# A change to a kernel

A Trainium2 kernel in raw Bass. Each change is traced through the code before it is run; then its result is given, and at the end why.

## The inputs

From the reference program:

~~~python
D_MODEL = 1024
BATCH = 1
SEQ = 256
DEPTH = 1
N_META = 16
BLOCK = 128
PAD_FRONT = BLOCK - N_META
N_HEADS = 8
QK_NOPE = 64
QK_ROPE = 32
V_DIM = 64
Q_LORA = 256
KV_LORA = 128
ROPE_THETA = 10000.0
ATTN_SCALE = (QK_NOPE + QK_ROPE) ** -0.5
ATTN_WIDTH = N_HEADS * V_DIM
CONV_DIM = 512
CONV_GROUPS = 8
CONV_W = 3
MIX_WIDTH = ATTN_WIDTH + CONV_DIM
IN_COLS = Q_LORA + KV_LORA + QK_ROPE + 3 * CONV_DIM
SPLITS = [Q_LORA, Q_LORA + KV_LORA, Q_LORA + KV_LORA + QK_ROPE,
          Q_LORA + KV_LORA + QK_ROPE + CONV_DIM, Q_LORA + KV_LORA + QK_ROPE + 2 * CONV_DIM]
N_GROUPS = 4
EXPERTS_PER_GROUP = 8
N_EXPERTS = N_GROUPS * EXPERTS_PER_GROUP
TOP_K = 2
D_FF = 256
EPS = 1e-6
NEG_INF = -1e30
POOL_WIDTH = 512
POOL_WINDOWS = (2, 4, 8, 16)
N_POOL_GROUPS = len(POOL_WINDOWS)
POOL_GROUP = POOL_WIDTH // N_POOL_GROUPS
N_Q_HEADS = 8
N_KV_HEADS = 2
HEAD_DIM = 64
Q_GROUP = N_Q_HEADS // N_KV_HEADS
Q_WIDTH = N_Q_HEADS * HEAD_DIM
KV_WIDTH = N_KV_HEADS * HEAD_DIM
def setup_inputs(seed=0):
    out = dict(first_inputs(seed))
    for name, value in second_inputs(seed + 1).items():
        if name != "x":
            out[name + "_2"] = value
    return out
def setup_inputs(seed=0):
    import zlib
    import numpy as np
    out = dict(_drawn_inputs(seed))
    spreads = {}
    factors = {'b_group_router': 4.423,
     'b_expert_router': 2.716,
     'norm_mix_2': 3.51,
     'pool_scale_2': 4.219,
     'sink_2': 64.0,
     'norm_ffn_2': 8.0}
    for name, (base, spread) in spreads.items():
        noise = np.random.default_rng([zlib.crc32(name.encode()), seed]).standard_normal(out[name].shape)
        drawn = base * np.exp(spread * noise) if base else spread * noise
        out[name] = __import__('jax').numpy.asarray(drawn.astype(out[name].dtype))
    for name, factor in factors.items():
        out[name] = (out[name] * factor).astype(out[name].dtype)
    return out
~~~

## The kernel

This version passes the check below. Parts that the changes do not touch are left out, as marked.

~~~python
from contextlib import ExitStack
import concourse.bass as bass
from concourse import mybir
F32 = mybir.dt.float32
F32R = mybir.dt.float32r
I32 = mybir.dt.int32
ALU = mybir.AluOpType
ACT = mybir.ActivationFunctionType
AX = mybir.AxisListType
P = 128
D = 1024
DT = D // P
TOK = 256
NT = TOK // P
# ... lines 15 to 26 left out
GROUPS, PER_GROUP, EXPERTS, FF = 4, 8, 32, 256
# ... lines 28 to 77 left out
V_GMIX = 0
V_GQ = V_GMIX + DT
# ... lines 80 to 82 left out
V_GCONV = V_GATT + CT
V_GFFN = V_GCONV + CT
V_GMIX2 = V_GFFN + DT
V_GFFN2 = V_GMIX2 + DT
V_PSC = V_GFFN2 + DT
# ... lines 88 to 98 left out
def two_blocks(nc, x, meta, consts, small, gains, positions, stream, out):
    ctx = ExitStack()
    with ctx:
# ... lines 102 to 107 left out
        h = sb("h", [P, NT, D])
        cst = sb("cst", [P, CN])
        vec = sb("vec", [P, VN])
        gain = sb("gain", [P, D])
# ... lines 112 to 120 left out
        xh = halved(single, NT, D)
        xl = halved(single[:, NT * D:2 * NT * D], NT, D)
        sel = halved(single[:, 2 * SLOT:], NT, PER_GROUP * CAP)
        selT = halved(single[:, 5 * SLOT // 2:], PAIRS, TOK)
        yh = single[:, 3 * SLOT:3 * SLOT + D]
        yl = single[:, 3 * SLOT + D:4 * SLOT]
# ... lines 127 to 152 left out
        xn = cut(NT + 1, D)
# ... lines 154 to 172 left out
        meta_raw = mrg.rearrange("p a b -> p (a b)")[0:META, 0:D]
# ... lines 174 to 177 left out
        gmix = work[:, cmix_at:cmix_at + NT * D].rearrange("p (a b) -> p a b", b=D)
        mix = work[:, cmix_at - NT * D:cmix_at].rearrange("p (a b) -> p a b", b=D)
# ... lines 180 to 182 left out
        mixb = xg.rearrange("p a b -> p (a b)").rearrange("p (a b) -> p a b", b=D)
        late = cst[:, C_DIST:C_QS]
        route = late.rearrange("p (a b) -> p a b", b=NT * EXPERTS)
# ... lines 186 to 198 left out
        xn2 = cut(NT, D)
        squares_at = top[0]
        at_hi, at_lo = cut(CT, TOK, dt=F32R), cut(CT, TOK, dt=F32R)
        squares = work[:, squares_at:squares_at + NT * D].rearrange("p (a b) -> p a b", b=D)
# ... lines 203 to 226 left out
        ssa, msa, rsa = scol(2), scol(2), scol(2)
        ssb, msb, rsb = scol(2), scol(2), scol(2)
        ssc, msc, rsc = scol(2), scol(2), scol(2)
        ssd, msd, rsd = scol(2), scol(2), scol(2)
        ssc2, msc2, ssd2, msd2 = scol(2), scol(2), scol(2), scol(2)
        sse, mse, rse = scol(2), scol(2), scol(2)
        ssf, msf, rsf = scol(2), scol(2), scol(2)
        ssf2, msf2 = ssc2, msc2
        sse2, mse2 = ssd2, msd2
        nsink = scol(HEADS)
        esink = scol(16)
        posf = scol(3)
        rs_sq, conv_scale = scol(3), scol(4)
        x_in, x1_in, out_st = sem("x_in"), sem("x1_in"), sem("out_st")
        const_in, const2_in, gain_in = sem("const_in"), sem("const2_in"), sem("gain_in")
        full = [sem(f"slot_full{i}") for i in range(SLOTS)]
        full2 = [sem(f"slot2_full{i}") for i in range(SLOTS)]
        used, split_used = sem("slots_used"), sem("split_used")
        names = """init ss_done rs_done xn_done turn_ps turn_act turn_dve z_ps z_sb rz_done zn_done kr_done
            conv_ps gc_sb conv_done convg_done mrg_high t3_ps c_sb kr_sb q_ps q_sb kn_ps kn_sb v_ps v_sb qr_done
            qt_ps qt_act qt_dve s_ps pad_done cu_done nm_done e_done p_done pt_ps pt_sb o_ps sq_done ssm_ps msm_done
            rsm_done mix_ps mix_done h1_done xh_done xl_done hst_ps hst_sb lg_ps route_a route_b route_c route_d
            chosen_done rank_ps rounds_done sgu_ps ssg_done hs_done cms_done gmix_done gmoe_done dve_step pool_step sin_in tab_done
            sel_done rank_step st_ps st_sb xg_ps xg_act xg_dve gu_ps sg_done ht_done ht_ps hid_done y_ps yh_done yl_done
            moe_done h2_done z2_ps z2_sb q2_ps q2_sb k2_ps k2_sb v2_ps v2_sb g_ps g_sb zpad_done dp_done
            yp_ps yp_sb s2_ps nm2_done e2_done p2_done pt2_ps pt2_sb o2_ps o2_sb sig_done br_ps br_sb
            mg_done h3_ps h3_done f_ps fsg_done fh_sum fh_high fh_done facc_ps whi_done wlo_done o2_low yp_low mg_sum mg_high att_low cm_ps cm_sb sqs_done h4_done hg_done y_done""".split()
        s = {n: sem(n) for n in names}
        def is_aside(n):
            return ASIDE_AT <= n < ASIDE_END or AGAIN_AT <= n < AGAIN_END
        def aside_number(n):
            return n - ASIDE_AT - 1 if n < ASIDE_END else n - AGAIN_AT
        def ring_number(n):
            return n if n < ASIDE_AT else n - ASIDE if n < AGAIN_AT else n - ASIDE - AGAIN
        def ring_entry(r):
            return r if r < ASIDE_AT else r + ASIDE if r + ASIDE < AGAIN_AT else r + ASIDE + AGAIN
        def home(n):
            if not is_aside(n):
                return ring[:, ring_number(n) % SLOTS, :]
            i = aside_number(n)
            if i < 0:
                return yields[:]
            if i in (5, 6):
# ... lines 270 to 287 left out
        def split_columns(k, half):
            return slice(half * D, 4 * ZA if k < 2 and half else (half + 1) * D)
# ... lines 290 to 292 left out
        def split_high_half(act, k, half):
# ... lines 294 to 299 left out
            act.activation(w_hi[k % HIGHS][:, a], ring[:, place, a], ACT.Copy).then_inc(s["whi_done"], 1)
        def split_low_half(dve, k, half):
# ... lines 302 to 304 left out
            dve.tensor_tensor(ring_r[:, place, a], ring[:, place, a], w_hi[k % HIGHS][:, a].bitcast(F32), ALU.subtract
# ... lines 306 to 330 left out
        def attention_out(act, hp):
            act.wait_ge(s["o_ps"], 4 * (hp + 1))
            act.activation(mrg_hi[:, hp, :], ps[:, 6 + hp % 2, 0:TOK], ACT.Copy, scale=vec[:, V_GATT + hp:V_GATT + hp + 1])
            act.activation(sq[:, hp, :], ps[:, 6 + hp % 2, 0:TOK], ACT.Square).then_inc(s["sq_done"], 1)
        def attention_low(dve, hp):
            dve.wait_ge(s["sq_done"], CT + hp + 1)
            dve.scalar_tensor_tensor(mrg_lo[:, hp, :], ps[:, 6 + hp % 2, 0:TOK], vec[:, V_GATT + hp:V_GATT + hp + 1],
                                     mrg_hi[:, hp, :].bitcast(F32), ALU.mult, ALU.subtract).then_inc(s["att_low"], 1)
        def attention2_out(act, hp):
            act.wait_ge(s["o2_ps"], 4 * (hp + 1))
            act.activation(at_hi[:, hp, :], ps[:, 6 + hp % 2, 0:TOK], ACT.Copy).then_inc(s["o2_sb"], 1)
        def attention2_low(dve, hp):
            dve.wait_ge(s["o2_sb"], hp + 1)
            dve.tensor_tensor(at_lo[:, hp, :], ps[:, 6 + hp % 2, 0:TOK], at_hi[:, hp, :].bitcast(F32), ALU.subtract
# ... lines 345 to 365 left out
        def _(sp):
            sp.dma_start(cst[:, 0:C_FIRST], consts[:, 0:C_FIRST]).then_inc(const_in, 16)
            sp.dma_start(h[:, 0, :], x[0:P, :]).then_inc(x_in, 16)
            sp.dma_start(h[:, 1, :], x[P:TOK, :]).then_inc(x1_in, 16)
            sp.dma_start(vec[:, 0:V_RB], small[:, 0:V_RB]).then_inc(const_in, 16)
            for n in range(2):
                sp.dma_start(ring[:, n, 0:4 * ZA], stream[n][:, 0:4 * ZA]).then_inc(full[n], 16)
            sp.dma_start(vec[:, V_RB:], small[:, V_RB:]).then_inc(const2_in, 16)
# ... lines 374 to 376 left out
            for n in order:
                if is_aside(n):
                    if n >= AGAIN_AT:
                        sp.wait_ge(used, aside[1] + n - AGAIN_AT + 1)
                    if n == aside[1]:
                        sp.wait_ge(s["o_ps"], 2 * HEADS)
                        sp.wait_ge(s["convg_done"], CT)
                    if n == aside[6]:
                        sp.wait_ge(s["mix_ps"], 2 * NT)
                    if n == aside[8]:
                        sp.wait_ge(s["h1_done"], 2 * NT)
                    sp.dma_start(home(n), stream[entry_at(n)]).then_inc(x1_in if n == aside[0] else full2[aside_number(n)], 16)
                    continue
                gone = ring_entry(ring_number(n) - SLOTS)
                if 0 <= gone < Q_SLOT:
                    sp.wait_ge(split_used, gone + 1)
                elif Q_SLOT + 2 <= gone < SPLIT1 + 2:
                    sp.wait_ge(split_used, gone - 2 + 1)
                elif gone >= 0:
                    sp.wait_ge(used, gone + 1)
                sp.dma_start(home(n), stream[entry_at(n)]).then_inc(full[ring_number(n) % SLOTS], 16)
            sp.wait_ge(s["rounds_done"], 1)
            rounds = sp.value_load(rounds_i[0:1, 0:1], min_val=1, max_val=ROUNDS)
            with sp.Fori(LOOPED, rounds * GROUPS) as it:
                g = sp.snap(it % GROUPS)
                for k in range(MOE_GROUP):
                    n = B1 + LOOPED * MOE_GROUP + k
                    sp.wait_ge(used, it * MOE_GROUP + (B1 + k - SLOTS + 1))
                    sp.dma_start(home(n), stream[bass.ds(g * MOE_GROUP + B1 + k, 1)].rearrange("a p f -> p (a f)")
                                 ).then_inc(full[ring_number(n) % SLOTS], 16)
            sp.dma_start(gain[:], gains[:, 1, :]).then_inc(gain_in, 16)
            for n in range(B2 + FFN_SLOTS):
                if n < SLOTS:
                    sp.wait_ge(used, rounds * (GROUPS * MOE_GROUP) + (B1 + n - SLOTS + 1))
                else:
                    sp.wait_ge(split_used, SPLIT1 + n - SLOTS + 1)
                sp.dma_start(ring[:, place2(n), :], stream[B1 + GROUPS * MOE_GROUP + n]
# ... lines 414 to 419 stand in the diff
            sp.wait_ge(out_st, 16 * 2 * NT)
        @block.scalar
        def _(act):
            act.dma_start(meta_raw, meta).then_inc(x_in, 16)
            act.dma_start(pos_i[:], positions).then_inc(const_in, 16)
            act.wait_ge(s["init"], 1)
            act.activation(conv_scale[:, 0:1], conv_scale[:, 0:1], ACT.Copy)
            act.wait_ge(const_in, 48)
            for t in range(DT):
                act.wait_ge(s["turn_ps"], t + 1)
                act.activation(x_hi[:, t, :], ps[:, t, 0:COLS], ACT.Copy,
                               scale=vec[:, V_GMIX + t:V_GMIX + t + 1]).then_inc(s["turn_act"], 1)
                if t % 4 == 3:
                    split_high_half(act, 0, t // 4)
            split_high(act, 1)
            act.wait_ge(x_in, 32)
            act.activation(xn[0:META, 0, :], meta_raw, ACT.Square, accum_out=ssx[0:META, 0:1])
            act.activation(xn[:, 1, :], h[:, 0, :], ACT.Square, accum_out=ssx[:, 1:2])
            act.wait_ge(x1_in, 16)
            act.activation(xn[:, 2, :], h[:, 1, :], ACT.Square, accum_out=ssx[:, 2:3]).then_inc(s["ss_done"], 1)
            split_high(act, 2)
            split_high(act, 3)
            act.wait_ge(s["rs_done"], 1)
            for i, m, _ in TILES:
                act.wait_ge(s["z_ps"], i + 1)
                rs = rsx[0:m, i:i + 1]
                act.activation(xn[0:m, i, 0:KVL], ps[0:m, i, QL:QL + KVL], ACT.Square, scale=rs, accum_out=ssz[0:m, i:i + 1])
                if i:
                    act.activation(xn[0:m, i, KVL:KVL + QL], ps[0:m, i, 0:QL], ACT.Square, scale=rs,
                                   accum_out=ssz[0:m, 2 + i:3 + i])
                q0 = 0 if i else QL
                act.activation(zt[0:m, i, q0:ZA], ps[0:m, i, q0:ZA], ACT.Copy, scale=rs).then_inc(s["z_sb"], 1)
            act.wait_ge(s["z_ps"], 4)
            act.activation(rs_row, ps[:, 6, 0:COLS], ACT.Copy).then_inc(s["z_sb"], 1)
# ... lines 454 to 458 left out
            def conv_gate(m):
# ... lines 460 to 462 left out
                act.activation(gct[:, m % 2, 0:TOK + 2], ps[:, conv_bank(m, 0), 0:TOK + 2], ACT.Copy).then_inc(s["gc_sb"], 1)
# ... lines 464 to 470 left out
            for f in range(QL // P):
                act.activation(cqT[:, f, :], ps[:, 1, f * TOK:(f + 1) * TOK], ACT.Copy,
                               scale=vec[:, V_GQ + f:V_GQ + f + 1]).then_inc(s["c_sb"], 1)
            act.wait_ge(s["t3_ps"], 2)
            act.activation(ckvT, ps[:, 2, 0:COLS], ACT.Copy, scale=vec[:, V_GKV:V_GKV + 1]).then_inc(s["c_sb"], 1)
            act.wait_ge(s["t3_ps"], 3)
            act.activation(kT[NOPE:QKD, :, :], ps[NOPE:QKD, 0, 0:COLS].unsqueeze(1).to_broadcast([ROPE, HEADS, COLS]),
                           ACT.Copy).then_inc(s["kr_sb"], 1)
# ... lines 479 to 481 left out
            for i in range(NT):
                act.wait_ge(s["q_ps"], i + 1)
                act.activation(qtok[:, i, :], two_banks(4 + 2 * i)[:, 0:HEADS * QKD], ACT.Copy).then_inc(s["q_sb"], 1)
            act.wait_ge(s["pad_done"], 1)
            for i, m in enumerate((P, P, META)):
                act.wait_ge(s["v_ps"], i + 1)
                act.activation(v1[0:m, i, :].rearrange("p (a j b) -> p a j b", j=3, b=VD)[:, :, 0:3:2, :],
                               ps[0:m, 4 + i, :].rearrange("p (a j b) -> p a j b", j=2, b=VD), ACT.Copy
                               ).then_inc(s["v_sb"], 1)
            for hp in range(0, HEADS // 2, 2):
                act.wait_ge(s["qt_ps"], hp + 1)
                act.activation(qT[0:QKD, 2 * hp:2 * hp + 2, :], ps[0:QKD, qt_bank(hp), :].rearrange("p (a b) -> p a b", b=TOK),
                               ACT.Copy).then_inc(s["qt_act"], 1)
            split_high(act, 7)
            def beside(u):
# ... lines 497 to 507 left out
                if u == 7:
                    act.wait_ge(s["conv_ps"], 3 * CT)
                    conv_square(3)
                    for m in range(CT):
                        act.activation(mrg_hi[:, CT + m, :], mrg[:, m, :], ACT.Copy,
                                       scale=vec[:, V_GCONV + m:V_GCONV + m + 1]).then_inc(s["mrg_high"], 1)
# ... lines 514 to 520 left out
            for u in range(2 * HEADS + 1):
                if u < 2 * HEADS:
                    nk = META + P if u % 2 == 0 else COLS
                    act.wait_ge(s["nm_done"], u + 1)
                    act.activation(pm1[:, u % 3, 0:nk], pm1[:, u % 3, 0:nk], ACT.Exp, bias=nmx[:, u:u + 1], scale=-1.0,
                                   accum_out=psum_[:, u:u + 1]).then_inc(s["e_done"], 1)
                if u:
# ... lines 528 to 532 left out
                    act.activation(pt1[:, w % 2, 0:full_k], ps[:, 3 + w % 2, 0:full_k], ACT.Copy)
                    act.activation(pt1[0:META, w % 2, full_k:full_k + P], ps[0:META, 3 + w % 2, full_k:full_k + P],
                                   ACT.Copy).then_inc(s["pt_sb"], 1)
                    if FILL <= w < FILL + 4 * NT and (w - FILL) % 2:
                        j = (w - FILL) // 2
                        act.wait_ge(s["cm_ps"], j + 1)
                        act.activation(cmix[:, j, :], ps[:, share_bank(j), :], ACT.Copy).then_inc(s["cm_sb"], 1)
                beside(u)
            attention_out(act, CT - 1)
            for i in range(NT):
                act.wait_ge(s["mix_done"], 2 * i + 2)
                act.activation(two_banks(2 * i), mix[:, i, :], ACT.Square, accum_out=ssa[:, i:i + 1]).then_inc(s["ss_done"], 1)
            for t in range(DT):
                act.wait_ge(s["turn_ps"], 8 + 2 * (t // 4 + 1))
                act.activation(tT[:, t, 0:P], ps[:, 4 + t // 4, (t % 4) * P:(t % 4 + 1) * P], ACT.Copy,
                               scale=vec[:, V_GFFN + t:V_GFFN + t + 1]).then_inc(s["turn_act"], 1)
            act.wait_ge(s["turn_act"], 8 + DT)
            for i in range(NT):
                act.wait_ge(s["h1_done"], 2 * i + 2)
                act.activation(two_banks(4 - 2 * i), h[:, i, :], ACT.Square, accum_out=ssb[:, i:i + 1]).then_inc(s["ss_done"], 1)
            for i in range(NT):
                act.wait_ge(s["rs_done"], 3 + i + 1)
                act.activation(xh[:, i, :], h[:, i, :], ACT.Copy, scale=rsb[:, i:i + 1]).then_inc(s["xh_done"], 1)
            act.wait_ge(s["route_a"], 1)
            act.activation(route[:, 1, 0:NT * GROUPS], route[:, 1, 0:NT * GROUPS], ACT.Exp).then_inc(s["route_b"], 1)
            act.wait_ge(s["route_c"], 1)
            act.activation(route[:, 12, 0:NT], route[:, 12, 0:NT], ACT.Exp).then_inc(s["route_d"], 1)
            def shared_silu():
                act.wait_ge(s["sgu_ps"], NT)
                for i in range(NT):
                    act.activation(sg_s[:, i, :], ps[:, 3, i * FF:(i + 1) * FF], ACT.Silu, scale=rsb[:, i:i + 1]
                                   ).then_inc(s["ssg_done"], 1)
            def column_half(n):
                return slice(n * 512, (n + 1) * 512)
            def sum_squares(n):
                for i in range(NT):
                    act.wait_ge(s["moe_done"], 1 + n * (i + 1))
                    act.activation(xn2[:, i, column_half(n)], ps[:, 2 * i + n, :], ACT.Square, accum_out=(ssc, ssc2)[n][:, i:i + 1]
                                   ).then_inc(s["ss_done"], 1)
            def moe_group(it, first=False, ending=False):
                for t in (0, 1, 4, 5):
                    act.wait_ge(s["xg_ps"], it * (DT // 2) + (t // 2 + 1))
                    act.activation(xg[:, t, :], ps[:, gather_bank(t), (t % 2) * TOK:(t % 2 + 1) * TOK], ACT.Copy,
                                   scale=vec[:, V_GFFN + t:V_GFFN + t + 1]).then_inc(s["xg_act"], 1)
                if first:
                    act.wait_ge(s["rounds_done"], 1)
                    shared_silu()
                for p in range(PAIRS):
# ... lines 581 to 583 left out
                    act.activation(hid, ps[:, 5, 0:FF].rearrange("p (a b) -> p a b", b=P), ACT.Copy
                                   ).then_inc(s["hid_done"], 1)
                    for n in range(2):
                        act.wait_ge(s["y_ps"], it * (2 * PAIRS) + (2 * p + n + 1))
                        act.activation(yh[:, n * 512:(n + 1) * 512], ps[:, 6 + n, :], ACT.Copy,
                                       scale=wsl[:, p:p + 1]).then_inc(s["yh_done"], 1)
# ... lines 590 to 597 left out
            def row_squares(i):
                for n, sums in enumerate((ssd, ssd2)):
                    act.wait_ge(s["h2_done"], 2 * i + n + 1)
                    act.activation(xn2[:, i, column_half(n)], h[:, i, column_half(n)], ACT.Square, accum_out=sums[:, i:i + 1]
# ... lines 602 to 607 left out
            for t in range(DT):
                act.wait_ge(s["turn_ps"], 16 + t + 1)
                act.activation(u_hi[:, t, :], ps[:, t, 0:TOK], ACT.Copy,
                               scale=vec[:, V_GMIX2 + t:V_GMIX2 + t + 1]).then_inc(s["turn_act"], 1)
# ... lines 612 to 616 left out
            act.activation(row2, ps[:, 7, 0:TOK], ACT.Copy).then_inc(s["z2_sb"], 1)
# ... lines 618 to 622 left out
            for c in range(2):
                rows = slice((1 - c) * HD, (2 - c) * HD)
                last = act.activation(k2T[rows, c + 1, :], ps[rows, 1, 0:TOK], ACT.Copy)
            last.then_inc(s["k2_sb"], 1)
            def values_out():
                act.wait_ge(s["v2_ps"], 1)
                for i in range(NT):
                    for j in (0, 2):
                        last = act.activation(v2[:, i, :].rearrange("p (a j b) -> p a j b", j=3, b=HD)[:, :, j, :],
                                              ps[:, 6, i * P:(i + 1) * P].rearrange("p (a b) -> p a b", b=HD), ACT.Copy,
                                              scale=rsd[:, i:i + 1])
                last.then_inc(s["v2_sb"], 1)
            for u in range(2 * HEADS + 1):
                if u < 2 * HEADS:
                    hd = u // 2
                    act.wait_ge(s["nm2_done"], u + 1)
                    act.activation(pm2[:, u % 3, :], pm2[:, u % 3, :], ACT.Exp, bias=nmx[:, u:u + 1], scale=-1.0,
                                   accum_out=psum_[:, u:u + 1])
                    act.activation(esink[:, u:u + 1], vec[:, V_SINK + hd:V_SINK + hd + 1], ACT.Exp,
                                   bias=nmx[:, u:u + 1]).then_inc(s["e2_done"], 1)
                if u:
                    w = u - 1
                    act.wait_ge(s["pt2_ps"], w + 1)
                    act.activation(pt2[:, w % 2, :], ps[:, 4 + w % 2, 0:TOK], ACT.Copy).then_inc(s["pt2_sb"], 1)
# ... lines 647 to 654 left out
            for m in range(4):
                act.wait_ge(s["yp_ps"], m + 1)
                act.activation(yp_hi[:, m, :], ps[:, (4, 5, 0, 1)[m], 0:TOK], ACT.Copy,
                               scale=vec[:, V_PSC + m:V_PSC + m + 1]).then_inc(s["yp_sb"], 1)
# ... lines 659 to 661 left out
            for m in range(DT):
# ... lines 663 to 665 left out
                act.activation(mg_hi[:, m, :], gate[:, m, 0:TOK], ACT.Copy).then_inc(s["mg_high"], 1)
            for n in range(19, B2 + 2):
                split_high(act, SPLIT1 + n)
            def row_squares3(i):
                for n, sums in enumerate((sse, sse2)):
                    act.wait_ge(s["h3_done"], 2 * i + n + 1)
                    act.activation(squares[:, i, column_half(n)], h[:, i, column_half(n)], ACT.Square,
                                   accum_out=sums[:, i:i + 1]).then_inc(s["ss_done"], 1)
            row_squares3(0)
            for t in range(DT):
                act.wait_ge(s["turn_ps"], 24 + t + 1)
                act.activation(u_hi[:, t, :], ps[:, turned_bank(t), 0:TOK], ACT.Copy,
                               scale=vec[:, V_GFFN2 + t:V_GFFN2 + t + 1]).then_inc(s["turn_act"], 1)
# ... lines 679 to 684 left out
            for m in range(F2T):
                act.wait_ge(s["f_ps"], m + 1)
                act.activation(fpart[:, m % 2, :].rearrange("p (a b) -> p a b", b=TOK), ffn_banks(m)[:, :, TOK:2 * TOK], ACT.Copy
                               ).then_inc(s["fsg_done"], 1)
                if m == 0:
                    act.wait_ge(s["z2_ps"], 6)
                    act.activation(row2, ps[:, 3, 0:TOK], ACT.Copy).then_inc(s["z2_sb"], 1)
                share_high(m, 0)
                act.wait_ge(s["fh_sum"], 3 * m + 2)
                act.activation(fsg[:, m % 4, :], fsum[:, m % 2, 0:TOK], ACT.Silu).then_inc(s["fsg_done"], 1)
                share_high(m, 1)
                act.wait_ge(s["fh_sum"], 3 * m + 3)
                act.activation(fh_hi[:, m % 4, :], fh[:, m % 4, :], ACT.Copy).then_inc(s["fh_high"], 1)
                share_high(m, 2)
            def last_squares(i, n):
                act.wait_ge(s["h4_done"], 2 * i + n + 1)
                act.activation(ps[:, 2 * i + n, :], h[:, i, column_half(n)], ACT.Square, accum_out=(ssf, ssf2)[n][:, i:i + 1]
                               ).then_inc(s["ss_done"], 1)
            def result(i, n):
                act.wait_ge(s["rs_done"], 11 + i + 1)
                a = column_half(n)
                act.wait_ge(s["hg_done"], 2 * i + n + 1)
                act.activation(xn2[:, i, a], xn2[:, i, a], ACT.Copy, scale=rsf[:, i:i + 1]).then_inc(s["y_done"], 1)
# ... lines 708 to 716 stand in the diff
            def rstd(ss, ms, rs, n, done):
                pool.tensor_scalar(ms, ss, 1.0 / n, EPS, ALU.mult, ALU.add).then_inc(s["pool_step"], 1)
                steps[0] += 1
                pool.wait_ge(s["pool_step"], steps[0])
                power(ms, rs).then_inc(done, 1)
            def power(ms, rs):
                return pool.tensor_tensor(rs, ms, cst[:, C_NHALF:C_NHALF + 1].to_broadcast([P, rs.shape[1]]), ALU.pow)
            for a, value in ((kT[QKD:P, :, :], 0.0), (ones_s, 1.0), (qT[QKD:P, :, :], 0.0)):
                pool.memset(a, value).then_inc(s["pool_step"], 1)
                steps[0] += 1
                pool.wait_ge(s["pool_step"], steps[0])
            pool.memset(v1, 0.0).then_inc(s["pad_done"], 1)
            pool.wait_ge(s["pad_done"], 1)
            pool.wait_ge(const_in, 48)
            pool.wait_ge(s["ss_done"], 1)
            rstd(ssx, msx, rsx, D, s["rs_done"])
            pool.wait_ge(s["z_sb"], 3)
            pool.tensor_scalar(msz[:, 0:3], ssz[:, 0:3], 1.0 / KVL, EPS, ALU.mult, ALU.add).then_inc(s["pool_step"], 1)
# ... lines 735 to 760 left out
            power(msm, rsm).then_inc(s["rsm_done"], 1)
            for k, (ss, ms, rs) in enumerate(((ssa, msa, rsa), (ssb, msb, rsb))):
                for i in range(NT):
                    pool.wait_ge(s["ss_done"], 1 + NT * k + i + 1)
                    rstd(ss[:, i:i + 1], ms[:, i:i + 1], rs[:, i:i + 1], D, s["rs_done"])
# ... lines 766 to 768 left out
            def half_mean(count, ss, ms):
                pool.wait_ge(s["ss_done"], count)
                pool.tensor_scalar(ms, ss, 1.0 / D, EPS, ALU.mult, ALU.add).then_inc(s["pool_step"], 1)
                steps[0] += 1
            def rstd_halves(count, ss, ms, ms2, rs):
                pool.wait_ge(s["ss_done"], count)
                pool.wait_ge(s["pool_step"], steps[0])
                pool.tensor_scalar(ms2, ss, 1.0 / D, ms, ALU.mult, ALU.add).then_inc(s["pool_step"], 1)
# ... lines 777 to 787 left out
            for c, w in enumerate(POOL_WINDOWS):
# ... lines 789 to 803 left out
                pool.tensor_tensor(dp[:, c, :], dp[:, c, :], zp[:, c, PAD:PAD + TOK], ALU.subtract).then_inc(s["dp_done"], 1)
# ... lines 805 to 808 left out
            for i in range(NT):
                a = slice(i, i + 1)
                half_mean(17 + 2 * i + 1, ssf[:, a], msf[:, a])
                rstd_halves(17 + 2 * i + 2, ssf2[:, a], msf[:, a], msf2[:, a], rsf[:, a])
        @block.vector
        def _(dve):
# ... lines 815 to 825 left out
            for t in range(DT):
                dve.wait_ge(s["turn_act"], t + 1)
                dve.scalar_tensor_tensor(x_lo[:, t, :], ps[:, t, 0:COLS], vec[:, V_GMIX + t:V_GMIX + t + 1],
                                         x_hi[:, t, :].bitcast(F32), ALU.mult, ALU.subtract).then_inc(s["turn_dve"], 1)
# ... lines 830 to 858 left out
            def rope(x1, x2, cos, sin, o1, o2, temps):
# ... lines 860 to 864 left out
                dve.tensor_tensor(o1, a, b, ALU.subtract)
# ... lines 866 to 922 left out
            def beside(u):
# ... lines 924 to 938 left out
                if u == 8:
                    for m in range(CT):
                        dve.wait_ge(s["mrg_high"], m + 1)
                        dve.scalar_tensor_tensor(mrg_lo[:, CT + m, :], mrg[:, m, :], vec[:, V_GCONV + m:V_GCONV + m + 1],
                                                 mrg_hi[:, CT + m, :].bitcast(F32), ALU.mult, ALU.subtract
# ... lines 944 to 967 left out
            dve.wait_ge(s["rsm_done"], 1)
# ... lines 969 to 971 left out
            def mixed(i):
                for n in range(2):
                    j = 2 * i + n
                    dve.wait_ge(s["mix_ps"], j + 1)
                    dve.wait_ge(s["cms_done"], j + 1)
                    dve.scalar_tensor_tensor(mix[:, i, n * 512:(n + 1) * 512], ps[:, j, :], rsm[:, 2 * i:2 * i + 1],
                                             cmix[:, j, :], ALU.mult, ALU.add).then_inc(s["mix_done"], 1)
            def with_gain(i):
                dve.wait_ge(s["mix_done"], 2 * i + 2)
                dve.tensor_tensor(gmix[:, i, :], mix[:, i, :], gain[:], ALU.mult).then_inc(s["gmix_done"], 1)
            def added(i):
                dve.wait_ge(s["rs_done"], 1 + i + 1)
                dve.wait_ge(s["gmix_done"], i + 1)
                for n in range(2):
                    a = slice(n * 512, (n + 1) * 512)
                    dve.scalar_tensor_tensor(h[:, i, a], gmix[:, i, a], rsa[:, i:i + 1], h[:, i, a], ALU.mult, ALU.add
                                             ).then_inc(s["h1_done"], 1)
# ... lines 989 to 1001 left out
            def rt_(k, w):
                a = route[:, k, 0:NT * w]
                return a if w == 1 else halves(a, w)
            def wide(a, w):
                return a.unsqueeze(2).to_broadcast([P, NT, w])
            def first_max(x, k, w):
                link(dve.tensor_reduce(rt_(k, 1), x, AX.X, ALU.max))
                for i in range(NT):
                    last = dve.scalar_tensor_tensor(rt_(k + 2, w)[:, i, :], x[:, i, :], rt_(k, 1)[:, i:i + 1],
                                                    cst[:, C_DESC:C_DESC + w], ALU.is_equal, ALU.mult)
                link(last)
                link(dve.tensor_reduce(rt_(k + 3, 1), rt_(k + 2, w), AX.X, ALU.max))
                link(dve.tensor_tensor(rt_(k + 4, w), rt_(k + 2, w), wide(rt_(k + 3, 1), w), ALU.is_equal))
                return rt_(k, 1), rt_(k + 4, w)
            W = GROUPS + EXPERTS
            for i in range(NT):
                dve.wait_ge(s["lg_ps"], i + 1)
                dve.wait_ge(s["rs_done"], 3 + i + 1)
                last = dve.scalar_tensor_tensor(logit[:, i, :], ps[:, i, 0:W], rsb[:, i:i + 1], vec[:, V_RB:V_RB + W],
                                                ALU.mult, ALU.add)
            link(last)
            gl, el = logit[:, :, 0:GROUPS], logit[:, :, GROUPS:W]
            gmax, group = first_max(gl, 2, GROUPS)
            dve.tensor_tensor(rt_(1, GROUPS), gl, wide(gmax, GROUPS), ALU.subtract).then_inc(s["route_a"], 1)
            link(dve.tensor_scalar(rt_(7, GROUPS), group, BIG, -BIG, ALU.mult, ALU.add))
            em = rt_(8, EXPERTS)
            link(dve.tensor_tensor(em.rearrange("p a (b c) -> p a b c", c=PER_GROUP),
                                   el.rearrange("p a (b c) -> p a b c", c=PER_GROUP),
                                   rt_(7, GROUPS).unsqueeze(3).to_broadcast([P, NT, GROUPS, PER_GROUP]), ALU.add))
            m1, h1 = first_max(em, 13, EXPERTS)
            link(dve.scalar_tensor_tensor(rt_(9, EXPERTS), h1, -2 * BIG, em, ALU.mult, ALU.add))
            m2, h2 = first_max(rt_(9, EXPERTS), 18, EXPERTS)
            dve.tensor_tensor(rt_(12, 1), m2, m1, ALU.subtract).then_inc(s["route_c"], 1)
            dve.tensor_tensor(chosen, h1, h2, ALU.add).then_inc(s["chosen_done"], 1)
            def low_rows(i):
                dve.wait_ge(s["xh_done"], i + 1)
                dve.scalar_tensor_tensor(xl[:, i, :], h[:, i, :], rsb[:, i:i + 1], xh[:, i, :].bitcast(F32),
                                         ALU.mult, ALU.subtract).then_inc(s["xl_done"], 1)
            dve.wait_ge(s["chosen_done"], 1)
            link(dve.tensor_scalar(rankp[:, :, 0:EXPERTS], chosen, -1e4, 1e4, ALU.mult, ALU.add))
            low_rows(0)
            dve.wait_ge(s["rank_ps"], 1)
            link(dve.tensor_tensor(rankp[:, :, 0:EXPERTS], rankp[:, :, 0:EXPERTS], halves(ps[:, 2, 0:NT * EXPERTS], EXPERTS),
                                   ALU.add))
            def weights_and_rounds():
                dve.wait_ge(s["route_b"], 1)
                link(dve.tensor_reduce(rt_(0, 1), rt_(1, GROUPS), AX.X, ALU.add))
                dve.wait_ge(s["route_d"], 1)
                link(dve.tensor_scalar(rt_(10, 1), rt_(12, 1), 1.0, None, ALU.add))
                link(dve.tensor_tensor(rt_(10, 1), rt_(10, 1), rt_(0, 1), ALU.mult))
                link(dve.reciprocal(rt_(10, 1), rt_(10, 1)))
                link(dve.tensor_tensor(rt_(11, 1), rt_(10, 1), rt_(12, 1), ALU.mult))
                link(dve.tensor_tensor(comb, h1, wide(rt_(10, 1), EXPERTS), ALU.mult))
                link(dve.tensor_tensor(rt_(9, EXPERTS), h2, wide(rt_(11, 1), EXPERTS), ALU.mult))
                link(dve.tensor_tensor(comb, comb, rt_(9, EXPERTS), ALU.add))
                link(dve.tensor_reduce(cnt[:, 0:1], ps[:, 2, NT * EXPERTS:(NT + 1) * EXPERTS], AX.X, ALU.max))
                link(dve.tensor_scalar(cnt[:, 1:2], cnt[:, 0:1], 1.0 / CAP, 0.5 - 0.5 / CAP, ALU.mult, ALU.add))
                link(dve.tensor_scalar(cnt[:, 2:3], cnt[:, 1:2], ROUND_MAGIC, None, ALU.add))
                link(dve.tensor_scalar(cnt[:, 3:4], cnt[:, 2:3], -ROUND_MAGIC, None, ALU.add))
                link(dve.tensor_scalar(cnt[:, 4:5], cnt[:, 3:4], 1.0, None, ALU.max))
                link(dve.tensor_scalar(cnt[:, 5:6], cnt[:, 4:5], float(GROUPS), -1.0, ALU.mult, ALU.add))
                dve.tensor_copy(rounds_i[:], cnt[:, 4:6]).then_inc(s["rounds_done"], 1)
            def select(ranks):
                for i in range(NT):
                    last = dve.tensor_tensor(
                        halves(sel[:, i, :], CAP), ranks[:, i, :].unsqueeze(2).to_broadcast([P, PER_GROUP, CAP]),
                        cst[:, C_IOTA:C_IOTA + CAP].unsqueeze(1).to_broadcast([P, PER_GROUP, CAP]), ALU.is_equal)
                last.then_inc(s["sel_done"], 1)
                return last
# ... lines 1071 to 1078 left out
            def shared_rows():
                dve.wait_ge(s["hst_ps"], 1)
                dve.tensor_copy(hs, halves(ps[:, 5, :], TOK)).then_inc(s["hst_sb"], 1)
            def column_half(n):
                return slice(n * 512, (n + 1) * 512)
            def with_moe_gain(i, n):
                dve.wait_ge(s["ss_done"], 6 + 2 * n + i)
                a = column_half(n)
                dve.tensor_tensor(mixb[:, i, a], ps[:, 2 * i + n, :], gain[:, a], ALU.mult).then_inc(s["gmoe_done"], 1)
            def moe_group(it, ranks=None, ahead=None, first=False, shared=False, ending=False):
# ... lines 1089 to 1102 left out
                for p in range(PAIRS):
# ... lines 1104 to 1116 left out
                    for n in range(2):
                        dve.wait_ge(s["yh_done"], it * (2 * PAIRS) + (2 * p + n + 1))
                        dve.scalar_tensor_tensor(yl[:, n * 512:(n + 1) * 512], ps[:, 6 + n, :], wsl[:, p:p + 1],
                                                 yh[:, n * 512:(n + 1) * 512].bitcast(F32), ALU.mult, ALU.subtract
# ... lines 1121 to 1139 left out
            for i in range(NT):
                dve.wait_ge(s["rs_done"], 5 + i + 1)
                dve.wait_ge(s["gmoe_done"], 3 + i)
                for n in range(2):
                    a = column_half(n)
                    dve.scalar_tensor_tensor(h[:, i, a], mixb[:, i, a], rsc[:, i:i + 1], h[:, i, a], ALU.mult, ALU.add
                                             ).then_inc(s["h2_done"], 1)
            for t in range(DT):
                dve.wait_ge(s["turn_act"], 16 + t + 1)
                dve.scalar_tensor_tensor(u_lo[:, t, :], ps[:, t, 0:TOK], vec[:, V_GMIX2 + t:V_GMIX2 + t + 1],
                                         u_hi[:, t, :].bitcast(F32), ALU.mult, ALU.subtract).then_inc(s["turn_dve"], 1)
# ... lines 1151 to 1202 left out
            for m in range(4):
                dve.wait_ge(s["yp_sb"], m + 1)
                dve.scalar_tensor_tensor(yp_lo[:, m, :], ps[:, (4, 5, 0, 1)[m], 0:TOK], vec[:, V_PSC + m:V_PSC + m + 1],
                                         yp_hi[:, m, :].bitcast(F32), ALU.mult, ALU.subtract).then_inc(s["yp_low"], 1)
            for m in range(DT):
# ... lines 1208 to 1216 left out
                dve.tensor_tensor(mg_lo[:, m, :], gate[:, m, 0:TOK], mg_hi[:, m, :].bitcast(F32), ALU.subtract
# ... lines 1218 to 1220 left out
            for i in range(NT):
                for n in range(2):
                    a = column_half(n)
                    dve.wait_ge(s["h3_ps"], 2 * i + n + 1)
                    dve.tensor_tensor(h[:, i, a], h[:, i, a], ps[:, 6 * i + n, :], ALU.add).then_inc(s["h3_done"], 1)
            for t in range(DT):
                dve.wait_ge(s["turn_act"], 24 + t + 1)
                dve.scalar_tensor_tensor(u_lo[:, t, :], ps[:, turned_bank(t), 0:TOK], vec[:, V_GFFN2 + t:V_GFFN2 + t + 1],
                                         u_hi[:, t, :].bitcast(F32), ALU.mult, ALU.subtract).then_inc(s["turn_dve"], 1)
# ... lines 1230 to 1238 left out
            for m in range(F2T):
# ... lines 1240 to 1245 left out
                dve.tensor_tensor(fsum[:, m % 2, 0:TOK], fsum[:, m % 2, 0:TOK], row2, ALU.mult).then_inc(s["fh_sum"], 1)
                share_low(m, 0)
                dve.wait_ge(s["fsg_done"], 2 * m + 2)
                dve.tensor_tensor(fh[:, m % 4, :], fsg[:, m % 4, :], fsum[:, m % 2, TOK:2 * TOK], ALU.mult
                                  ).then_inc(s["fh_sum"], 1)
                share_low(m, 1)
                dve.wait_ge(s["fh_high"], m + 1)
                dve.tensor_tensor(fh_lo[:, m % 4, :], fh[:, m % 4, :], fh_hi[:, m % 4, :].bitcast(F32), ALU.subtract
                                  ).then_inc(s["fh_done"], 1)
                share_low(m, 2)
            dve.wait_ge(gain_in, 48)
            for i in range(NT):
                for n in range(2):
                    a = column_half(n)
                    dve.wait_ge(s["facc_ps"], 2 * i + n + 1)
                    dve.scalar_tensor_tensor(h[:, i, a], ps[:, 2 * i + n, :], rse[:, i:i + 1], h[:, i, a], ALU.mult, ALU.add
                                             ).then_inc(s["h4_done"], 1)
                    dve.wait_ge(s["h4_done"], 2 * i + n + 1)
                    dve.tensor_tensor(xn2[:, i, a], h[:, i, a], gain[:, a], ALU.mult).then_inc(s["hg_done"], 1)
            dve.wait_ge(s["rs_done"], 11 + NT)
            dve.wait_ge(s["hg_done"], 2 * NT)
            dve.tensor_scalar(xn2[:, 1, a], xn2[:, 1, a], rsf[:, 1:2], None, ALU.mult).then_inc(s["y_done"], 1)
        @block.tensor
        def _(pe):
            def mm(o, lhsT, rhs, start, stop, **kw):
                return pe.matmul(o, lhsT, rhs, start=start, stop=stop, **kw)
            def turn(o, a, rows=P):
                return pe.transpose(o, a, ident[0:rows, 0:rows])
            def split_ready(k, half):
                pe.wait_ge(s["wlo_done"], 2 * k + half + 1)
            def triple(o, stat_hl, mov_hl, first, last_k):
                (ah, al), (bh, bl) = stat_hl, mov_hl
                begin = mm(o, ah, bh, first, False, skip_group_check=True)
                mm(o, ah, bl, False, False, skip_group_check=True)
                return begin, mm(o, al, bh, False, last_k, skip_group_check=True)
            def chunk(o, k, half, acts, frees=0, turned_from=None, bank=0):
                split_ready(k, half)
                for t in range(DT):
                    if turned_from is not None:
                        pe.wait_ge(s["turn_dve"], turned_from + max(t, bank) + 1)
                    c = half * D + t * P
                    begin, last = triple(o, [w[:, c:c + P] for w in split_pair(k)], [a[:, t] for a in acts],
                                         t == 0, t == DT - 1)
# ... lines 1289 to 1321 left out
            for t in range(2, DT):
                split_ready(t // 4, (t % 4) * ZA // D if t % 4 < 2 else 1)
# ... lines 1324 to 1429 left out
            def conv_share(j, m):
# ... lines 1431 to 1435 left out
                c = (m % 2) * D + n * 512
# ... lines 1437 to 1463 left out
            def mix_share(m, pieces):
                split_ready(10 + m // 2, m % 2)
                pe.wait_ge(s["att_low"], m + 1)
                for j in pieces:
                    i, n = j // 2, j % 2
                    c = (m % 2) * D + n * 512
                    begin, last = triple(ps[:, j, :], [x[:, m, i * P:(i + 1) * P] for x in (mrg_hi, mrg_lo)],
                                         [w[:, c:c + 512] for w in split_pair(10 + m // 2)], m == 0, m == CT - 1)
                    if m == CT - 1:
                        last.then_inc(s["mix_ps"], 1)
# ... lines 1474 to 1487 left out
            for i in range(NT):
                idle_products(ps[:, 7, :], w_hi[2][:, 0:P], w_hi[2][:, 0:512], 0 if i else 6)
                for t in range(DT):
                    if t % 4 == 0:
                        pe.wait_ge(s["h1_done"], 2 * i + t // 4 + 1)
# ... lines 1493 to 1509 left out
                last.then_inc(s["lg_ps"], 1)
# ... lines 1511 to 1534 left out
            def shared_turned():
# ... lines 1536 to 1539 left out
                last.then_inc(s["hst_ps"], 1)
            def shared_down():
                slot_ready(pe, SH_DOWN_AT)
                pe.wait_ge(s["hst_sb"], 1)
                for i in range(NT):
                    for n in range(2):
                        for f in range(2):
                            last = mm(ps[:, 2 * i + n, :], hs[:, f, i * P:(i + 1) * P],
                                      home(SH_DOWN_AT)[:, f * D + n * 512:f * D + (n + 1) * 512], False, False,
# ... lines 1549 to 1551 left out
            def moe_group(it, g, moe_slot, freed, first=False, shared=False, ending=False):
# ... lines 1553 to 1558 left out
                if first:
                    pe.wait_ge(s["xh_done"], NT)
                def gather(chunks):
# ... lines 1562 to 1565 left out
                    if first and 0 in chunks:
                        pe.wait_ge(s["xl_done"], NT)
# ... lines 1568 to 1696 left out
            for t in range(DT):
                pe.wait_ge(s["turn_dve"], 10 + t + 1)
                for c, t in [(0, 0)] if t == 0 else [(0, 1), (1, 0), (1, 1)] if t == 1 else [(0, t), (1, t)]:
                    w = w_hi[SPLIT1 % HIGHS][:, c * D + t * P:c * D + (t + 1) * P]
                    mm(ps[:, c, 0:TOK], w, u_hi[:, t, :], t == 0, False, skip_group_check=True)
                    mm(ps[:, c, 0:TOK], w, u_lo[:, t, :], False, False, skip_group_check=True)
            for c in range(2):
                split_ready(SPLIT1, c)
                for t in range(DT):
                    last = mm(ps[:, c, 0:TOK], split_pair(SPLIT1)[1][:, c * D + t * P:c * D + (t + 1) * P], u_hi[:, t, :],
# ... lines 1707 to 1721 left out
            def values(i):
                for t in range(DT):
                    begin, last = triple(ps[:, 6, i * P:(i + 1) * P], [u[:, t, i * P:(i + 1) * P] for u in (u_hi, u_lo)],
                                         [w[:, D + t * P:D + (t + 1) * P] for w in split_pair(SPLIT1 + 4)], t == 0, t == DT - 1)
# ... lines 1726 to 1788 left out
            for m in range(DT):
# ... lines 1790 to 1793 left out
                for b, src in ((0, (yp_hi, yp_lo)), (1, (at_hi, at_lo))):
                    for k in range(4):
                        c = (m % 2) * D + (4 * b + k) * P
# ... lines 1797 to 1802 left out
            for k in range(DT):
# ... lines 1804 to 1806 left out
                for q in range(2 * NT):
                    i, nn = q // 2, q % 2
                    c = (k % 2) * D + nn * 512
# ... lines 1810 to 1823 left out
            def ffn_gate_up(m):
# ... lines 1825 to 1828 left out
                for b in range(2):
# ... lines 1830 to 1836 left out
                    for t in range(DT):
                        if m == b == 0:
                            pe.wait_ge(s["turn_dve"], 18 + max(t, 1) + 1)
                        c = b * D + t * P
# ... lines 1841 to 1847 left out
            def ffn_down(i2):
# ... lines 1849 to 1855 left out
                for k, (m, q) in enumerate(steps):
# ... lines 1857 to 1859 left out
                    c = (m % 2) * D + nn * 512
# ... lines 1861 to 1898 left out
def packed(inputs):
# ... lines 1900 to 1906 left out
    route = np.concatenate([np.asarray(inputs["w_group_router"])[0], np.asarray(inputs["w_expert_router"])[0]], 1)
    route = route.reshape(DT, P, -1).transpose(1, 0, 2).reshape(P, -1)
    maps = np.asarray(inputs["w_pool_group_2"])[0].transpose(1, 0, 2).reshape(P, -1)
    small = np.concatenate([
# ... lines 1911 to 1913 left out
        over(inputs["b_group_router"]), over(inputs["b_expert_router"]), over(inputs["sink_2"]), route, maps], 1)
# ... lines 1915 to 1917 left out
def weight_stream(inputs):
# ... lines 1919 to 1934 left out
    put(wi[0:D // 2, 0:ZA])
    put(wi[D // 2:D, 0:ZA])
# ... lines 1937 to 1979 left out
def kernel(**inputs):
# ... lines 1981 to 1996 left out
    out = nc.dram_tensor("out_dram", (TOK, D), F32, kind="ExternalOutput").ap()
    two_blocks(nc, *args, out)
    r = run_bass_kernel_spmd(nc, [{f"{n}_dram": a for n, a in arrays.items()}], core_ids=[0])
    return r.results[0]["out_dram"].reshape(1, TOK, D)
~~~

## The check

Each version is built for the chip and then run in the instruction-level simulator with its race detector on. The run must end, and the outputs must be finite and agree with the reference within bounds. A version can fail by a data race, a semaphore race, a deadlock, NaN or inf, wrong values, a read of memory that it has not written, or a refusal by the build. The simulator fills memory that was never written with NaN and refuses most reads of bytes that still belong to an earlier tile. The race detector takes semaphore waits and drains, with what follows from them, as order. Queue order serves between TensorE's matmuls and transposes, except in the row-tile case below; on another engine it does not order a compute instruction's write after an earlier compute instruction's read, whatever the distance. It also counts as data races, when nothing orders them, two engines on one PSUM bank and 32-partition quadrant, reads included; two matmuls from different row tiles of one tiling mode into one bank and quadrant; and two Pool instructions in which different Q7 cores both read or both write the same 16 partitions, the cores being counted from each operand's start partition. A wait on an engine's compute instruction covers its earlier compute instructions. Most reads of SBUF or PSUM bytes last written under another tensor's name are refused, padding included.

## Change 1, to the kernel above

~~~diff
--- before.py
+++ after.py
@@ -414,6 +414,8 @@
                              ).then_inc(full2[n % SLOTS], 16)
             for i in range(NT):
                 for n in range(2):
+                    if i == 1 and n == 0:
+                        continue
                     sp.wait_ge(s["y_done"], n + 1 if i == 0 else 2 * NT)
                     sp.dma_start(out[i * P:(i + 1) * P, n * 512:(n + 1) * 512], xn2[:, i, n * 512:(n + 1) * 512]
                                  ).then_inc(out_st, 16)
@@ -708,9 +710,11 @@
             for i, n in ((0, 0), (0, 1), (1, 0)):
                 last_squares(i, n)
             result(0, 0)
+            last_squares(1, 1)
             result(0, 1)
-            last_squares(1, 1)
             result(1, 0)
+            act.wait_ge(s["y_done"], 2 * NT)
+            act.dma_start(out[P:TOK, 0:512], xn2[:, 1, column_half(0)]).then_inc(out_st, 16)
         @block.gpsimd
         def _(pool):
             steps = [0]
~~~

### Trace

1. The hunks in diff order.
 - Sync queue: a `continue` skips the output DMA and its wait for `i == 1, n == 0`. This touches `out_st`, `y_done`, `xn2[:, 1, 0:512]` and `out[128:256, 0:512]`.
 - ScalarE tail: `last_squares(1, 1)` moves from after `result(0, 1)` to before it. This touches PSUM bank 3, `ssf2[:, 1:2]`, `ss_done`, and the place of `y_done` increments relative to it.
 - ScalarE end: a wait `y_done >= 2 * NT` is added, then a DMA of `xn2[:, 1, column_half(0)]` to `out[P:TOK, 0:512]`, adding 16 to `out_st`.

2. Hunk 1, coverage and count. Sync now issues (0,0), (0,1) and (1,1), which is 48 on `out_st`. ScalarE adds 16, giving 64. The final `sp.wait_ge(out_st, 16 * 2 * NT)` asks for 64, so it needs all four DMAs in full. All four quarters of `out` are written once, and `column_half(0)` is `slice(0, 512)`, the skipped quarter. This closes by the count.

3. Hunk 3, the new DMA. ScalarE is an allowed HWDGE issuer, and the operands are SBUF to DRAM, both fp32 [128, 512]. Is its source complete? `y_done` has four increments: three from `result` for (0,0), (0,1), (1,0), and one from VectorE's `dve.tensor_scalar(xn2[:, 1, a], ...)`. The wait for 4 needs all of them, including ScalarE's own preceding `result(1, 0)`. This closes on `act.wait_ge(s["y_done"], 2 * NT)`.

4. Hunk 2, deadlock question. `last_squares(1, 1)` waits `h4_done >= 4`. VectorE reaches that by its loop over `facc_ps` and its own `h4_done`, with no wait on `y_done` or on a `result`. VectorE then waits `rs_done >= 13`. Pool supplies it after `ss_done >= 21` (17 + 2 + 2), which ScalarE's four squares supply. ScalarE's `result(0, 0)`, ahead of the moved call, needs `rs_done >= 12`, available from `ss_done` 18 and 19. No cycle exists.

5. Hunk 2, `ss_done` numbering. The squares still run in the order (0,0), (0,1), (1,0), (1,1), so counts 18 to 21 keep their meaning for `half_mean` and `rstd_halves`. Bank 3 is read by VectorE's add for (1,1) before `h4_done` 4, and the square waits for that value. Closed.

6. Hunk 2, meaning of `y_done` values. Sync waits `n + 1` for `i == 0`: 1 for (0,0), then 2 for (0,1). Can an increment other than that of `result(0, 1)` supply the second count?
 - Old order: `result(0, 0)`, `result(0, 1)`, `last_squares(1, 1)`. VectorE's increment depends on `rs_done` 13, thus on `ss_done` 21, thus on the completion of that square, and a wait on it covers earlier ScalarE instructions. VectorE's increment was therefore always after both row-0 results.
 - New order: `result(0, 0)`, `last_squares(1, 1)`, `result(0, 1)`, `result(1, 0)`. Now `ss_done` 21 covers only `result(0, 0)`.

7. First wait under the new order. For `y_done >= 1`, VectorE's increment still follows `result(0, 0)` through `ss_done` 21, Pool and `rs_done` 13. Count 1 can only come from `result(0, 0)`, so that DMA is sound.

8. Second wait. After `last_squares(1, 1)` completes, Pool runs `rstd_halves(21, ...)`, raises `rs_done` to 13, and VectorE passes `dve.wait_ge(s["rs_done"], 11 + NT)`. Its other wait is `hg_done >= 4`, which VectorE itself supplies. It then scales `xn2[:, 1, 512:1024]` and increments `y_done`. Is there any edge from `result(0, 1)` into that chain? Pool waits only on `ss_done` and `pool_step`, VectorE only on `rs_done` and `hg_done`; neither is raised by `result(0, 1)`. None exists. The second count may come from VectorE or from ScalarE, and the two increments are unordered.

9. Consequence. If VectorE's increment comes first, Sync's `y_done >= 2` passes and its DMA reads `xn2[:, 0, 512:1024]` while ScalarE may still be writing it in place. In the usual timing `result(0, 1)`, next in the ScalarE queue, likely lands before the Pool and VectorE chain ends, so values would probably be right. The detector judges order, however, and the wait can be met by different increments.

10. The remaining waits on `y_done`. Sync's last and ScalarE's new wait both ask for 4, the full total, so they are insensitive to who arrives when.

11. Weighing. Counts, coverage, legality and liveness close. The one fault is the Sync wait for 2, whose meaning rested on `last_squares(1, 1)` standing after `result(0, 1)`. It is an ambiguous semaphore wait on every schedule; the data race on the row-0 half is its consequence and ranks second. The forecast is a semaphore race on `y_done`.

Verdict before the run: it fails with a semaphore race (chance of passing: 5 in 100).

### Result

The version failed with a semaphore race.

~~~text
SemaphoreRace: DVE (I-3095) increments semaphore 255:y_done from 3 to 4 and is not ordered after SP (I-574)'s wait for it >= 2, which can be met by Activation (I-1566) (incremented it to 2) and also by this update: on hardware the wait may pass after either.
~~~

## Trying a fix

Steps 6 and 8 found it: DVE I-3095 is the `tensor_scalar` increment, SP I-574 the wait for 2, Activation I-1566 `result(0, 1)`. Row 0's count must come from ScalarE alone; counting VectorE's scale on `hg_done` keeps the moved square and adds no VectorE wait.

~~~diff
--- before.py
+++ after.py
@@ -417,5 +417,5 @@
                     if i == 1 and n == 0:
                         continue
-                    sp.wait_ge(s["y_done"], n + 1 if i == 0 else 2 * NT)
+                    sp.wait_ge(s["y_done" if i == 0 else "hg_done"], n + 1 if i == 0 else 2 * NT + 1)
                     sp.dma_start(out[i * P:(i + 1) * P, n * 512:(n + 1) * 512], xn2[:, i, n * 512:(n + 1) * 512]
                                  ).then_inc(out_st, 16)
@@ -714,5 +714,5 @@
             result(0, 1)
             result(1, 0)
-            act.wait_ge(s["y_done"], 2 * NT)
+            act.wait_ge(s["y_done"], 2 * NT - 1)
             act.dma_start(out[P:TOK, 0:512], xn2[:, 1, column_half(0)]).then_inc(out_st, 16)
         @block.gpsimd
@@ -1269,5 +1269,5 @@
             dve.wait_ge(s["rs_done"], 11 + NT)
             dve.wait_ge(s["hg_done"], 2 * NT)
-            dve.tensor_scalar(xn2[:, 1, a], xn2[:, 1, a], rsf[:, 1:2], None, ALU.mult).then_inc(s["y_done"], 1)
+            dve.tensor_scalar(xn2[:, 1, a], xn2[:, 1, a], rsf[:, 1:2], None, ALU.mult).then_inc(s["hg_done"], 1)
         @block.tensor
         def _(pe):
~~~

`y_done` now rises only through ScalarE's three results in queue order, so 1, 2 and 3 each name one result. `hg_done` reaches 5 only by VectorE's scale, after VectorE's own wait for 4, so the waits for 1 to 4 keep their meaning. Sync's last DMA waits for 5, ScalarE's for 3; `out_st` still totals 64 and no cycle arises. The risk is a left-out use of `hg_done`, which is unlikely. Chance of passing: 94 in 100.

The patched version passed the check.

The run confirms that Sync's counts on `y_done` now have one maker each, and that the moved square and both changed waits are sound in the check; the patched version was not run on a chip. The patch cures the fault and gives up no part of the change: VectorE gains no wait, and ScalarE's DMA now waits only for ScalarE's own results. That no left-out line waits on `hg_done` was a guess.

## Why change 1 failed

The rule behind the message decides: a wait for at least a count is a race when an increment ordered neither after that wait nor after the increments it counted could meet it.

Before the change the place of `last_squares(1, 1)` behind `result(0, 1)` was the whole protection. VectorE's closing scale needed that square's count, and a wait on the square covered the result ahead of it.

A chip could be harmed: the message says the wait may pass after either on hardware, and Sync could then copy a half that `result(0, 1)` has not finished scaling. Not run on a chip.

The trace in hindsight. The forecast was right; steps 6 and 8 decided it, and they hold. Step 8 takes Pool's raise of `rs_done` from `rstd_halves`, whose tail is left out; VectorE's printed wait `11 + NT`, which is 13, agrees with it. Step 9's view that values "would probably be right" is a guess about timing. The message's counts agree with it for the simulated run, in which VectorE's increment came last, from 3 to 4; they show nothing about another schedule. The data race ranked second was not reported. In the patched version only ScalarE's three results reach `y_done`, in queue order, so the wait for 2 covers `result(0, 1)` and that race is gone too.

To carry over. When a reordering moves an instruction past one that increments a semaphore, check whether another engine's increment of the same semaphore was ordered only through that old position, and test each intermediate wait value for a second maker that is ordered neither after the wait nor after the increments it counts.
